# A change to a kernel

A Trainium2 kernel in Tile. Each change is traced through the code before it is run; then its result is given, and at the end why.

## The inputs

From the reference program:

~~~python
D_MODEL = 1024
BATCH = 1
SEQ = 1024
DEPTH = 1
D_RNN = 1024
N_LRU_BLOCKS = 16
LRU_BLOCK = D_RNN // N_LRU_BLOCKS
CONV_WIDTH = 4
LRU_C = 8.0
ATTN_GROUPS = ((128, 1), (512, 4), (2048, 16))
N_GROUPS = len(ATTN_GROUPS)
HEADS_PER_GROUP = 4
HEAD_DIM = 128
ATTN_WIDTH = N_GROUPS * HEADS_PER_GROUP * HEAD_DIM
ATTN_OUT_WIDTH = HEADS_PER_GROUP * HEAD_DIM
ROPE_DIM = HEAD_DIM // 4
ROPE_THETA = 500000.0
Q_BLOCK = 128
N_BRANCHES = 2
D_FF = ((8 * D_MODEL // 3 + 255) // 256) * 256
IN_WIDTH = 2 * D_RNN + 3 * ATTN_WIDTH + N_BRANCHES * D_MODEL
EPS = 1e-6
NEG = -1e30
kernel_name = "hawk_dilated_attn_hybrid_block"
_drawn_inputs = setup_inputs
def setup_inputs(seed: int = 0) -> dict:
    key = jax.random.key(seed)
    ks = jax.random.split(key, 24)
    f32 = jnp.float32
    def nrm(k, shape, fan_in):
        return jax.random.normal(k, shape, f32) * (fan_in ** -0.5)
    def gain(k):
        return 1.0 + 0.02 * jax.random.normal(k, (DEPTH, D_MODEL), f32)
    x = jax.random.normal(ks[0], (BATCH, SEQ, D_MODEL), f32)
    offset = jax.random.randint(ks[1], (BATCH, 1), 0, 4096, dtype=jnp.int32)
    positions = offset + jnp.arange(SEQ, dtype=jnp.int32)[None, :]
    u = jax.random.uniform(ks[2], (DEPTH, D_RNN), f32, 0.9, 0.999)
    a_base = u ** (1.0 / LRU_C)
    lru_lambda = jnp.log(a_base) - jnp.log1p(-a_base)
    return {
        "x": x,
        "positions": positions,
        "pre_mix_norm": gain(ks[3]),
        "w_in": nrm(ks[4], (DEPTH, D_MODEL, IN_WIDTH), D_MODEL),
        "conv_w": nrm(ks[5], (DEPTH, CONV_WIDTH, D_RNN), CONV_WIDTH),
        "conv_b": 0.01 * jax.random.normal(ks[6], (DEPTH, D_RNN), f32),
        "w_rg": nrm(ks[7], (DEPTH, N_LRU_BLOCKS, LRU_BLOCK, LRU_BLOCK), LRU_BLOCK),
        "b_rg": 0.01 * jax.random.normal(ks[8], (DEPTH, D_RNN), f32),
        "w_ig": nrm(ks[9], (DEPTH, N_LRU_BLOCKS, LRU_BLOCK, LRU_BLOCK), LRU_BLOCK),
        "b_ig": 0.01 * jax.random.normal(ks[10], (DEPTH, D_RNN), f32),
        "lru_lambda": lru_lambda,
        "w_lru_proj": nrm(ks[11], (DEPTH, D_RNN, D_MODEL), D_RNN),
        "w_attn_proj": nrm(ks[12], (DEPTH, ATTN_OUT_WIDTH, D_MODEL), ATTN_OUT_WIDTH),
        "w_out": nrm(ks[13], (DEPTH, D_MODEL, D_MODEL), D_MODEL),
        "post_mix_norm": gain(ks[14]),
        "pre_ffn_norm": gain(ks[15]),
        "w_ffn_gate": nrm(ks[16], (DEPTH, D_MODEL, D_FF), D_MODEL),
        "w_ffn_up": nrm(ks[17], (DEPTH, D_MODEL, D_FF), D_MODEL),
        "w_ffn_down": nrm(ks[18], (DEPTH, D_FF, D_MODEL), D_FF),
        "post_ffn_norm": gain(ks[19]),
    }
def setup_inputs(seed=0):
    import zlib
    import numpy as np
    out = dict(_drawn_inputs(seed))
    spreads = {}
    factors = {'b_rg': 8.0,
     'b_ig': 8.0,
     'post_mix_norm': 3.489,
     'pre_ffn_norm': 3.426,
     'post_ffn_norm': 4.918}
    for name, (base, spread) in spreads.items():
        noise = np.random.default_rng([zlib.crc32(name.encode()), seed]).standard_normal(out[name].shape)
        drawn = base * np.exp(spread * noise) if base else spread * noise
        out[name] = __import__('jax').numpy.asarray(drawn.astype(out[name].dtype))
    for name, factor in factors.items():
        out[name] = (out[name] * factor).astype(out[name].dtype)
    return out
~~~

## The kernel

This version passes the check below. Parts that the changes do not touch are left out, as marked.

~~~python
import math
from contextlib import ExitStack, contextmanager
import concourse.bass as bass
import concourse.tile as tile
from concourse import mybir
from concourse._compat import with_exitstack
F32 = mybir.dt.float32
F32R = mybir.dt.float32r
I32 = mybir.dt.int32
AF = mybir.ActivationFunctionType
OP = mybir.AluOpType
PSUM = bass.MemoryType.PSUM
DRAM = bass.MemoryType.DRAM
S = 1024
D = 1024
KT = D // 128
NT = S // 128
NH = 4
NG = 3
DFF = 2816
NF = DFF // 128
EPS = 1e-6
NEG = -1e30
LRU_C = 8.0
QSCALE = 128 ** -0.5
WARM = 16
PRE = 4
# ... lines 28 to 30 left out
HB = (0, 1, 10, 19)
STEPS = tuple((s.split()[0], int(s.split()[1])) for s in "s0 0,e0 2,s1 2,e1 3,st 3,s2 3,e2 5,w2 6,mg 5,w1 6,v0 7,m0 8,a0 8,a1 8,w0 10,a2 11,a3 12,a4 14,a5 14".split(","))
STEPS0 = tuple((s.split()[0], int(s.split()[1])) for s in "s0 -3,e0 -3,s1 -2,e1 -2,st 0,s2 -1,e2 -1,mg 1,w2 1,w1 1,m0 4,w0 5,v0 -1,a0 4,a1 4,a2 5,a3 8,a4 8,a5 8".split(","))
EP0 = 178
EARLYA = ((188, (-3,)),)
EARLYW = ((185, 0), (189, 1))
UT = 2
EARLYP = {6: (0,), 7: (1,)}
ORDER = [(s[0], int(s[1])) for s in "t6 h1 p2 p3 x5 h0 t7 x6 x4 h2 x7 h3".split()]
# ... lines 40 to 43 left out
V_CB, V_BR, V_BI, V_LAM, V_CW, V_GP, V_END = 0, 8, 16, 24, 32, 64, 72
C_ID, C_M, C_M2, C_INV, C_SGN, C_END = 0, 128, 384, 512, 513, 514
def two_pi_parts():
    import numpy as np
    c1 = np.floor(2 * np.pi * 2 ** 9) / 2 ** 9
    c2 = np.floor((2 * np.pi - c1) * 2 ** 22) / 2 ** 22
    c3 = 2 * np.pi - c1 - c2
    return float(c1), float(c2), float(c3)
@with_exitstack
def block(ctx, tc, a, out):
    nc = tc.nc
    V, A, G, T = nc.vector, nc.scalar, nc.gpsimd, nc.tensor
    const = ctx.enter_context(tc.tile_pool(name="const", bufs=1))
    sm = ctx.enter_context(tc.tile_pool(name="sm", bufs=2))
    wctx = ExitStack()
    wp = wctx.enter_context(tc.tile_pool(name="wp", bufs=3, reuse_waits="tile"))
    vctx = ExitStack()
    vp = vctx.enter_context(tc.tile_pool(name="vp", bufs=2, reuse_waits="tile"))
    xctx = ExitStack()
    xf = xctx.enter_context(tc.tile_pool(name="xf", bufs=1, reuse_waits="tile"))
    rctx = ExitStack()
    w0p = rctx.enter_context(tc.tile_pool(name="w0p", bufs=2, reuse_waits="tile"))
    sctx = ExitStack()
    sp = sctx.enter_context(tc.tile_pool(name="sp", bufs=1, reuse_waits="tile"))
    bp = None
    hctx = ExitStack()
    hp = hctx.enter_context(tc.tile_pool(name="hp", bufs=4, side="right", reuse_waits="tile"))
    pp = ctx.enter_context(tc.tile_pool(name="pp", bufs=8, space=PSUM))
    dp = ctx.enter_context(tc.tile_pool(name="dp", bufs=1, space=DRAM))
    def b4(name, dt=F32, shape=(128, 1024)):
        return bp.tile(list(shape), dt, name=name, tag="b4")
    def ps(name="ps"):
        return pp.tile([128, 512], F32, name=name, tag="ps")
    def f(t):
        return t.bitcast(F32)
    def split(src, hi, lo, he=None, le=None):
        if he is G:
            G.tensor_scalar(hi, src, 1.0, 0.0, op0=OP.mult, op1=OP.add)
        else:
            A.activation(hi, src, AF.Copy)
        (le or V).tensor_sub(lo, src, f(hi))
    last_ld = [None]
    def load(dst, src):
        if last_ld[0] is None:
            last_ld[0] = nc.sync.dma_start(dst, src)
        else:
            with tc.issue_after(last_ld[0].ins):
                last_ld[0] = nc.sync.dma_start(dst, src)
    def wraw(name="wraw", shape=(128, 1024)):
        return wp.tile(list(shape), F32, name=name, tag="wraw", bufs=2)
    def load_split(src, hi, lo, he=None, le=None, raw=None):
        raw = raw or wraw()
        load(raw, src)
        split(raw, hi, lo, he, le)
    def wunit(src, n=1024, he=None, le=None, raw=None):
        hi = wp.tile([128, n], F32R, name="whi", tag="whi")
        lo = wp.tile([128, n], F32R, name="wlo", tag="wlo")
        load_split(src, hi, lo, he, le, raw and raw("wr"))
        return hi, lo
    def h_tiles(name):
        ts = [hp.tile([128, 4, 1024], F32R, name=f"{name}{u}", tag="h16") for u in range(2)]
        return ts, [ts[k // 4][:, k % 4, :] for k in range(KT)]
    def mm3(o, terms, first=True, last=True):
        n = len(terms)
        for i, (lh, ll, rh, rl) in enumerate(terms):
            T.matmul(o, lh, rh, start=(first and i == 0), stop=False)
            T.matmul(o, lh, rl, start=False, stop=False)
            T.matmul(o, ll, rh, start=False, stop=(last and i == n - 1))
    def gain_bc(ap, name, eng=None, mk=None):
        t = (mk or b4)(name)
        (eng.dma_start if eng else load)(t, bass.AP(tensor=ap.tensor, offset=ap.offset, ap=[[0, 128], [1, D]]))
        return t
    warm = sm.tile([128, 1], F32, name="warm", bufs=1)
    V.memset(warm, 1.0)
    A.activation(warm, warm, AF.Sqrt)
    epsc = sp.tile([128, 1], F32, name="epsc")
    V.memset(epsc, EPS)
    gneg, gpos = (sp.tile([128, 8], F32, name=n) for n in ("gneg", "gpos"))
    wz = sp.tile([128, 640], F32R, name="wz")
    V.memset(f(wz), 0.0)
    ones = sp.tile([128, 128], F32, name="ones")
    V.memset(ones, 1.0)
    pw = ps("pw")
    def keep_warm(n):
        for i in range(n):
            T.matmul(pw, wz[:, 0:128], wz[:, 128:640], start=True, stop=True)
    keep_warm(WARM)
    A.dma_start(gpos, a["vecs"][:, V_GP:V_END])
    cst = const.tile([128, C_END], F32, name="cst")
    A.dma_start(cst, a["consts"])
    vec = const.tile([128, V_GP], F32, name="vec")
# ... lines 135 to 138 left out
    def vcol(base, i):
        return vec[:, base + i:base + i + 1]
    last_act = [None]
    last_dve = [None]
    last_rb = [None]
    def rstd_of(ss):
        v = sm.tile([128, 1], F32, name="rv", bufs=4)
        V.tensor_scalar(v, ss, 1.0 / D, EPS, op0=OP.mult, op1=OP.add)
        s = sm.tile([128, 1], F32, name="rs", bufs=4)
        last_act[0] = A.activation(s, v, AF.Sqrt)
        r = sm.tile([128, 1], F32, name="rr", bufs=4)
        V.reciprocal(r, s)
        q = sm.tile([128, 1], F32, name="rq", bufs=4)
        V.scalar_tensor_tensor(q, r, v, r, op0=OP.mult, op1=OP.mult)
        V.tensor_scalar(q, q, -0.5, 1.5, op0=OP.mult, op1=OP.add)
        o = sm.tile([128, 1], F32, name="ro", bufs=4)
        last_dve[0] = V.tensor_mul(o, r, q)
        return o
    def norm_rows(src, gain, xn=None):
        if xn is None:
            xn = b4("xn")
        ss = sm.tile([128, 1], F32, name="ss", bufs=4)
        A.activation(xn, src, AF.Square, accum_out=ss)
        V.scalar_tensor_tensor(xn, src, rstd_of(ss), gain, op0=OP.mult, op1=OP.mult)
        return xn
    def nat(t, g):
        if g == 0:
            return t
        if g == 1:
            return t.rearrange("p (n i r) -> p n r i", n=2, r=4)
        return t.rearrange("p (m j) -> p j m", j=8)
    def srt(t, g):
        if g == 0:
            return t
        if g == 1:
            return t.rearrange("p (n r i) -> p n r i", n=2, r=4)
        return t.rearrange("p (j m) -> p j m", j=8)
    def half_in(p, g):
        if g == 0:
            return p
        if g == 1:
            return p.rearrange("p (i r) -> p r i", r=4)
        return p.rearrange("p (m j) -> p j m", j=8)
    def half_out(t, g, u):
        if g < 2:
            v = t[:, 512 * u:512 * u + 512]
            return v if g == 0 else v.rearrange("p (r i) -> p r i", r=4)
        return t.rearrange("p (j m) -> p j m", j=8)[:, :, 64 * u:64 * u + 64]
    def w_terms(w, k_, xh, xl, u, base=0):
        wh, wl = w
        c = slice(512 * u, 512 * u + 512)
        return [(wh[:, base + 128 * k:base + 128 * k + 128], wl[:, base + 128 * k:base + 128 * k + 128],
                 xh[k][:, c], xl[k][:, c]) for k in range(k_)]
    class Quad:
        pool = up = X = None
        P1B, W4 = 2, 1
        NAMES = dict(P1="b11", P2="b21", P6="t2", P7="t3", P5="t1", P3="b22", P4="t4")
        w = None
        def __init__(self, src, out, start=None, done=None):
            self.src, self.out, self.start, self.done = src, out, start, done
        def unit(self, src, names):
            hi = wp.tile([128, 1024], F32R, name="whi", tag="whi")
            lo = wp.tile([128, 1024], F32R, name="wlo", tag="wlo")
            split(src, hi, lo)
            for s, n in enumerate(names):
                c = slice(512 * s, 512 * s + 512)
                self.w[n] = hi[:, c], lo[:, c]
        def raw(self, s, name=None):
            if name:
                raw = Quad.pool.tile([128, 1024], F32, name=name)
            else:
                raw = wp.tile([128, 1024], F32, name="wraw", tag="wraw", bufs=2)
            load(raw, self.src[s])
            return raw
        def pre(self, name=None):
            self.w = {}
            self.unit(self.raw(0, name), ("P1", "P2"))
        def prep(self, first=None):
            r0, r1 = self.raw(0), self.raw(1)
            lo_, hi_ = slice(0, 512), slice(512, 1024)
            sa = Quad.pool.tile([128, 1024], F32, name="sa")
            sb = Quad.pool.tile([128, 1024], F32, name="sb")
            E = first or G
            E.tensor_add(sb[:, lo_], r1[:, lo_], r1[:, hi_])
            E.tensor_sub(sa[:, lo_], sb[:, lo_], r0[:, lo_])
            E.tensor_sub(sa[:, hi_], r0[:, lo_], r1[:, lo_])
            E.tensor_sub(sb[:, hi_], r0[:, hi_], sa[:, lo_])
            if self.w is None:
                self.w = {}
                self.unit(r0, ("P1", "P2"))
            self.unit(sa, ("P6", "P7"))
            self.unit(sb, ("P5", "P3"))
            h4 = Quad.pool.tile([128, 512], F32R, name="w4h", bufs=Quad.W4)
            l4 = Quad.pool.tile([128, 512], F32R, name="w4l")
            split(r1[:, hi_], h4, l4)
            self.w["P4"] = h4, l4
        def mm(self, p):
            bank = ps("pq")
            wh, wl = self.w[p]
            xh, xl = Quad.X[self.NAMES[p]]
            mm3(bank, [(wh[:, 128 * k:128 * k + 128], wl[:, 128 * k:128 * k + 128],
                        xh[:, k, :], xl[:, k, :]) for k in range(4)])
            return bank
        def start_mm(self):
            self.b = self.mm("P1"), self.mm("P2")
        def keep(self):
            self.p1 = Quad.pool.tile([128, 512], F32, name="p1", bufs=Quad.P1B)
            A.activation(self.p1, self.b[0], AF.Copy)
        def head(self):
            self.start_mm()
            self.keep()
        def first(self):
            if self.start:
                self.start()
            self.out(0, 0, self.b[1], self.p1)
        def body(self):
            def plus(bank, x):
                y = Quad.up.tile([128, 512], F32, name="uw", bufs=3)
                V.tensor_add(y, bank, x)
                return y
            u2 = plus(self.mm("P6"), self.p1)
            yield
            w = plus(self.mm("P5"), u2)
            yield
            self.out(0, 1, self.mm("P3"), w)
            yield
            bank = self.mm("P7")
            self.out(1, 1, bank, w)
            v = plus(bank, u2)
            yield
            self.out(1, 0, self.mm("P4"), v)
            if self.done:
                self.done()
            yield
    def run_quads(quads, pre, tick=None, first=None):
        quads[0].prep(first)
        for j in range(pre):
            quads[j].first()
        for j, q in enumerate(quads):
            if j + 1 < len(quads):
                quads[j + 1].prep()
            for _ in q.body():
                if tick:
                    tick()
            if pre <= j + 1 < len(quads):
                quads[j + 1].head()
                if tick:
                    tick()
                quads[j + 1].first()
                if tick:
                    tick()
    rtd = dp.tile([NG, 2, 16, S], F32, name="rtd")
    lv = const.tile([128, 6, 8], F32, name="lv")
    y, e, s_, s2, ac, c8 = (lv[:, i, :] for i in range(6))
    nc8 = e
    def decay_rates():
        lam = vec[:, V_LAM:V_LAM + 8]
        V.scalar_tensor_tensor(e, lam, -1.0, lam, op0=OP.mult, op1=OP.min)
        A.activation(e, e, AF.Exp)
        V.tensor_scalar(y, lam, -1.0, 0.0, op0=OP.mult, op1=OP.max)
        V.tensor_scalar(s2, e, 2.0, None, op0=OP.add)
        V.reciprocal(s_, s2)
        V.tensor_mul(s_, s_, e)
        V.tensor_mul(s2, s_, s_)
        V.tensor_scalar(ac, s2, 1.0 / 17, None, op0=OP.mult)
        for d in (15, 13, 11, 9, 7, 5, 3):
            V.scalar_tensor_tensor(ac, ac, 1.0 / d, s2, op0=OP.add, op1=OP.mult)
        V.scalar_tensor_tensor(ac, ac, 1.0, s_, op0=OP.add, op1=OP.mult)
        V.scalar_tensor_tensor(c8, ac, 2.0, y, op0=OP.mult, op1=OP.add)
        V.tensor_scalar(c8, c8, LRU_C, None, op0=OP.mult)
        V.tensor_scalar(nc8, c8, -1.0, None, op0=OP.mult)
    VT = {}
    vd = dp.tile([2, NG, S, 256], F32, name="vd")
    def v_block(pr, g, u):
        if g == 0:
            return vd[pr, g, 512 * u:512 * u + 512].rearrange("(p t) n -> p t n", t=4)
        if g == 1:
            return vd[pr, g, 512 * u:512 * u + 512].rearrange("(i r) n -> i r n", r=4)
        return vd[pr, g].rearrange("(i r) n -> i r n", r=8)[:, 4 * u:4 * u + 4]
    hth, hTh = h_tiles("hth")
    htl, hTl = h_tiles("htl")
    LO, HI = slice(0, 512), slice(512, 1024)
    def xq(name, shape=(128, 1024)):
        return xf.tile(list(shape), F32, name=name, tag="x", bufs=10)
    X = [xq("x", (128, 2, 512)) for _ in range(10)]
    xt = dict(zip(((0, 0), (0, 1), (1, 2), (1, 3), (2, 0), (2, 1), (1, 0), (1, 1), (0, 2), (0, 3)), X))
    x2 = [xt[2, j] for j in range(2)]
    def pair(ts, j, h):
        return ts[j // 2][:, 2 * (j % 2):2 * (j % 2) + 2, 512 * h:512 * h + 512]
    def x_load(h, j):
        load(xt[h, j], a["xT"][256 * j:256 * j + 256, 512 * h:512 * h + 512].rearrange("(k p) n -> p k n", p=128))
    W0, R0, XN = [], [], []
    def w0_load(j):
        R0.append(wraw() if j < 2 else w0p.tile([128, 1024], F32, name="w0r", tag="w0r"))
        load(R0[j], a["w_v0"][j])
    def w0_split(j):
        if j < 3:
            hi = wp.tile([128, 1024], F32R, name="whi", tag="whi")
            lo = wp.tile([128, 1024], F32R, name="wlo", tag="wlo")
        else:
            hi = sp.tile([128, 1024], F32R, name="w0h")
            lo = sp.tile([128, 1024], F32R, name="w0l")
        for k, c in enumerate((LO, HI)):
            gk = gpos[:, 2 * j + k:2 * j + k + 1]
            G.tensor_scalar(hi[:, c], R0[j][:, c], gk, 1.0, op0=OP.mult, op1=OP.mult)
            last_dve[0] = V.scalar_tensor_tensor(lo[:, c], R0[j][:, c], gk, f(hi[:, c]), op0=OP.mult, op1=OP.subtract)
        W0.append([t.rearrange("p (k n) -> p k n", n=512) for t in (hi, lo)])
    def put(h, j):
        hi = pair(hth, j, h)
        last_act[0] = A.activation(hi, xt[h, j], AF.Copy)
        last_dve[0] = V.tensor_sub(pair(htl, j, h), xt[h, j], f(hi))
    def row_load(t):
        XN.append(sp.tile([128, 1024], F32, name="xn", bufs=4))
        load(XN[t], a["x"][128 * t:128 * t + 128, :])
    def squares(t, ss):
        sq = sp.tile([128, 1024], F32, name="sq")
        last_act[0] = A.activation(sq, XN[t], AF.Square, accum_out=ss[:, t % 4:t % 4 + 1])
    def rates(ss):
        s = sp.tile([128, 4], F32, name="rs4", bufs=2)
        last_act[0] = A.activation(s, ss, AF.Sqrt, bias=epsc, scale=1.0 / D)
        r = sp.tile([128, 4], F32, name="rr4", bufs=2)
        V.reciprocal(r, s)
        e = sp.tile([128, 4], F32, name="re4", bufs=2)
        V.scalar_tensor_tensor(e, ss, D * EPS, r, op0=OP.add, op1=OP.mult)
        V.scalar_tensor_tensor(e, e, 1.0 / D, r, op0=OP.mult, op1=OP.mult)
        V.scalar_tensor_tensor(e, e, -3.0, r, op0=OP.add, op1=OP.mult)
        V.tensor_scalar(r, e, -0.5, None, op0=OP.mult)
        dg = sp.tile([128, 4, 128], F32, name="dg")
        for t in range(4):
            last_dve[0] = V.tensor_scalar(dg[:, t], ident, e[:, t:t + 1], None, op0=OP.mult)
        rb = ps("prb")
        last_rb[0] = T.matmul(rb, ones, dg.rearrange("p t n -> p (t n)"), start=True, stop=True)
        return r, rb
    def normed(h, j, rb):
        for k in range(2):
            x = xt[h, j][:, k]
            V.scalar_tensor_tensor(x, x, gneg[:, 2 * j + k:2 * j + k + 1], rb, op0=OP.mult, op1=OP.mult)
    def v0_mm(bk, h, j):
        def mm(k, t, i):
            c = slice(512 * h + 128 * t, 512 * h + 128 * t + 128)
            x, w = ((hTh, 0), (hTh, 1), (hTl, 0))[i]
            T.matmul(bk[t], x[k][:, c], W0[j][w][:, k % 2], start=(k == 0 and i == 0), stop=(k == KT - 1 and i == 2))
        if j == 0 and h == 0:
            for i in range(3):
                for k in range(2):
                    for t in range(4):
                        mm(k, t, i)
        else:
            for k in range(2 * j, 2 * j + 2):
                for t in range(4):
                    for i in range(3):
                        mm(k, t, i)
    def v0_out(bk, h, r):
        vs = sp.tile([128, 4, 512], F32, name="vs0")
        for t in range(4):
            A.activation(vs[:, t, :], bk[t], AF.Copy, scale=r[:, t:t + 1])
        for pr in range(2):
            G.dma_start(v_block(pr, 0, h), vs[:, :, 256 * pr:256 * pr + 256])
    def x_diff(n):
        for j in range(2):
            b11, b12, b21, b22 = (xt[h, 2 * u + j] for u in range(2) for h in range(2))
            o, p, q = dict(t1=(b11, b12, b11), t2=(x2[j], b22, b11), t4=(b21, b21, x2[j]), t3=(b12, b22, b12))[n]
            last_dve[0] = V.tensor_sub(o, p, q)
    for j in range(4):
        x_load(0, j)
        w0_load(j)
    for t in range(4):
        row_load(t)
    for j in range(2):
        x_load(1, j)
    for t in range(4, NT):
        row_load(t)
    for j in range(2, 4):
        x_load(1, j)
    V.tensor_scalar(gneg, gpos, -0.5, None, op0=OP.mult)
    bk0 = [ps("pv") for _ in range(4)]
    ss = [sp.tile([128, 4], F32, name=f"ss{h}") for h in range(2)]
    for j in range(4):
        if j == 0:
            w0_split(j)
            with tc.issue_after(last_dve[0].ins):
                put(0, j)
        else:
            with tc.issue_after(last_dve[0].ins):
                put(0, j)
                w0_split(j)
        if j < 3:
            v0_mm(bk0, 0, j)
    for t in range(4):
        squares(t, ss[0])
    r0, rb = rates(ss[0])
    with tc.issue_after(last_rb[0].ins):
        v0_mm(bk0, 0, 3)
    for j in range(2):
        put(1, j)
    for t in range(4, NT):
        squares(t, ss[1])
    with tc.issue_after(last_act[0].ins):
        for j in range(2, 4):
            put(1, j)
    for j in range(4):
        normed(0, j, rb)
    bk1 = [ps("pv") for _ in range(4)]
    v0_mm(bk1, 1, 0)
    r1, rb = rates(ss[1])
    with tc.issue_after(last_act[0].ins):
        v0_out(bk0, 0, r0)
    with tc.issue_after(last_rb[0].ins):
        v0_mm(bk1, 1, 1)
    v0_mm(bk1, 1, 2)
    v0_mm(bk1, 1, 3)
    with tc.issue_after(last_dve[0].ins):
        for j in range(4):
            normed(1, j, rb)
        for j in range(4):
            put(0, j)
    v0_out(bk1, 1, r1)
    sctx.close()
    tctx = ExitStack()
    tp = tctx.enter_context(tc.tile_pool(name="tp1", bufs=1, side="right", reuse_waits="tile"))
    X1 = {n: [tp.tile([128, 4, 512], F32R, name=f"{n}{s}1") for s in "hl"] for n in ("t1", "t3", "t4")}
    X1["b11"] = hth[0][:, :, LO], htl[0][:, :, LO]
    X1["t2"] = hth[0][:, :, HI], htl[0][:, :, HI]
    X1["b21"] = hth[1][:, :, LO], htl[1][:, :, LO]
    X1["b22"] = hth[1][:, :, HI], htl[1][:, :, HI]
    def x_split(n, src):
        for j in range(2):
            c = slice(2 * j, 2 * j + 2)
            A.activation(X1[n][0][:, c], src[j], AF.Copy)
            last_dve[0] = V.tensor_sub(X1[n][1][:, c], src[j], f(X1[n][0][:, c]))
    def x_sums(t, fl, x2c, X, names):
        c0 = slice(128 * t - 512, 128 * t - 384)
        c1 = slice(128 * t, 128 * t + 128)
        b11, b12 = fl[0][:, :, c0], fl[0][:, :, c1]
        b21, b22 = fl[1][:, :, c0], fl[1][:, :, c1]
        def put(n, src):
            if n in names:
                hi, lo = X[n][0][:, :, c0], X[n][1][:, :, c0]
                A.activation(hi, src, AF.Copy)
                V.tensor_sub(lo, src, f(hi))
        def diff(o, p, q):
            G.tensor_sub(o, p, q)
            return o
        put("t1", diff(b11, b12, b11))
        put("t2", diff(x2c, b22, b11))
        put("t4", diff(b21, b21, x2c))
        put("t3", diff(b12, b22, b12))
        put("b22", b22)
    def rope_tables():
        whole = [xq("rot") for _ in range(3)]
        pos_i, ang, nn, nh, tmp = (whole[i // 2][:, 384 * (i % 2):384 * (i % 2) + 384] for i in range(5))
        pos_i = pos_i.bitcast(I32)
        pos = a["positions"]
        A.dma_start(pos_i.rearrange("p (g n) -> p g n", g=NG),
                    bass.AP(tensor=pos.tensor, offset=pos.offset, ap=[[384, 8], [0, 16], [1, 384]]))
        V.tensor_copy(ang, pos_i)
        c1, c2, c3 = two_pi_parts()
        MAGIC = 1.5 * 2 ** 23
        V.tensor_scalar(ang, ang, cst[:, C_INV:C_INV + 1], None, op0=OP.mult)
        V.tensor_scalar(nn, ang, 1.0 / (2 * math.pi), MAGIC, op0=OP.mult, op1=OP.add)
        V.tensor_scalar(nn, nn, -MAGIC, None, op0=OP.add)
        V.tensor_scalar(nh, nn, 2.0 ** -11, MAGIC, op0=OP.mult, op1=OP.add)
        V.tensor_scalar(nh, nh, -MAGIC, 2.0 ** 11, op0=OP.add, op1=OP.mult)
        V.tensor_sub(tmp, nn, nh)
        for cc, parts in ((c1, (nh, tmp)), (c2, (nh, tmp)), (c3, (nn,))):
            for part in parts:
                V.scalar_tensor_tensor(ang, part, -cc, ang, op0=OP.mult, op1=OP.add)
        V.tensor_scalar(ang, ang, -math.pi, math.pi, op0=OP.max, op1=OP.min)
        V.scalar_tensor_tensor(tmp, ang, -1.0, ang, op0=OP.mult, op1=OP.min)
        V.tensor_scalar(tmp, tmp, math.pi / 2, None, op0=OP.add)
        A.activation(nn, ang, AF.Sin)
        A.activation(nh, tmp, AF.Sin)
        for s, src in ((0, nh), (1, nn)):
            for g in range(NG):
                (A if s else nc.sync).dma_start(rtd[g, s].rearrange("f (b n) -> b f n", b=8), src[:, 128 * g:128 * g + 128])
    def v_mm(w, n):
        wh, wl = (t.rearrange("p (k n) -> p k n", n=256) for t in w)
        xh, xl = X1[n]
        bk = [ps("pv") for _ in range(2)]
        for q in range(4):
            mm3(bk[q // 2][:, 256 * (q % 2):256 * (q % 2) + 256],
                [(xh[:, k, 128 * q:128 * q + 128], xl[:, k, 128 * q:128 * q + 128], wh[:, k, :], wl[:, k, :])
                     for k in range(4)])
        return bk
    def v_split(src):
        hi = wp.tile([128, 1024], F32R, name="whi", tag="whi")
        lo = wp.tile([128, 1024], F32R, name="wlo", tag="wlo")
        A.activation(hi, src, AF.Copy)
        last_dve[0] = V.tensor_sub(lo, src, f(hi))
        return hi, lo
    def v_start(g):
        return [v_mm(wunit(a["w_v"][0, g - 1, u]), n) for u, n in enumerate(("b11", "b21"))]
    def v_raw(g):
        r = [None] * 5
        for n in (2, 0, 3, 4, 1):
            if g == 1:
                r[n] = xq("vr")
            elif n in (2, 3):
                r[n] = w0p.tile([128, 1024], F32, name="vr", tag="w0r")
            elif n == 1:
                r[n] = xq("vr")
            else:
                r[n] = wraw()
            if n < 4:
                load(r[n], a["w_v"][n // 2, g - 1, n % 2])
        return r
    def v_sums(r):
        a11, a12, a21, a22, s3 = r
        V.tensor_sub(s3, a11, a21)
        V.tensor_add(a21, a21, a22)
        last_dve[0] = V.tensor_sub(a11, a21, a11)
    def v_sum4(r):
        V.tensor_sub(r[1], r[1], r[0])
    def v_quad(g, b, nxt, r, late=(), w1=None):
        def add2(name, bk, x, y=None):
            if y is None:
                y = xq(name)
            for n, c in enumerate((LO, HI)):
                V.tensor_add(y[:, c], bk[n], x[:, c])
            return y
        def out(pr, u, bk, x):
            t = vp.tile([128, 4, 256], F32, name="vs")
            add2(None, bk, x, t.rearrange("p q n -> p (q n)"))
            G.dma_start(vd[pr, g, 512 * u:512 * u + 512].rearrange("(q p) n -> p q n", p=128), t)
        a11, a12, a21, a22, s3 = r
        p1 = xq("vp1")
        for n, c in enumerate((LO, HI)):
            A.activation(p1[:, c], b[0][n], AF.Copy)
        out(0, 0, b[1], p1)
        late = list(late)
        def split_and(src):
            w = v_split(src)
            if late:
                late.pop(0)()
            return w
        u2 = add2("vu", v_mm(w1 or split_and(a11), "t2"), p1)
        w = add2("vw", v_mm(split_and(a21), "t1"), u2)
        out(0, 1, v_mm(split_and(a12), "b22"), w)
        bk = v_mm(v_split(s3), "t3")
        out(1, 1, bk, w)
        v = add2("vw", bk, u2)
        b2 = v_mm(v_split(a22), "t4")
        if nxt:
            nb = v_start(nxt)
        out(1, 0, b2, v)
        return nb if nxt else None
    b = v_start(2)
    r = v_raw(2)
    x_diff("t1")
    x_diff("t2")
    with tc.issue_after(last_dve[0].ins):
        v_sums(r)
    with tc.issue_after(last_dve[0].ins):
        x_split("t2", x2)
    with tc.issue_after(last_dve[0].ins):
        w1 = v_split(r[0])
    with tc.issue_after(last_dve[0].ins):
        x_split("t1", [xt[0, 0], xt[0, 1]])
        put(1, 2)
        x_diff("t3")
        put(1, 3)
    def late_t3():
        with tc.issue_after(last_dve[0].ins):
            v_sum4(r2)
            x_split("t3", [xt[1, 0], xt[1, 1]])
    def late_t4():
        x_diff("t4")
        x_split("t4", [xt[0, 2], xt[0, 3]])
    r2 = r
    b = v_quad(2, b, 1, r, (late_t3, late_t4), w1)
    r = v_raw(1)
    v_sums(r)
    v_sum4(r)
    rope_tables()
    v_quad(1, b, None, r)
    kinds = {n: dp.tile([8, 128, S], F32, name=n + "d") for n in ("xr", "gr", "gl", "ga")}
    qkd = dp.tile([NG, NH, 2, 128, S], F32, name="qkd")
    ld = dp.tile([8, 128, S], F32, name="ld")
    def proj(w0, w1, fn, dst, g=0):
        def start():
            q.fb = [op1.tile([128, 1024], F32, name="fb", bufs=3) for _ in range(2)]
        def out(n, u, bank, add):
            t = q.fb[n]
            o = half_out(t, g, u)
            V.tensor_add(o, half_in(bank, g), half_in(add, g))
            if fn is not None:
                A.activation(o, o, fn)
        def done():
            for n in range(2):
                G.dma_start(dst[n], q.fb[n])
        q = Quad((w0, w1), out, start, done)
        return q
    def wpair(name, fn, i):
        k = {"xr": "w_xr", "gr": "w_gr", "gl": "w_g", "ga": "w_g"}[name]
        b = 2 * i + (8 if name == "ga" else 0)
        return proj(a[k][b], a[k][b + 1], fn, kinds[name][2 * i:2 * i + 2])
    q1 = []
    for i in range(4):
        q1 += [wpair("gr", AF.Gelu_apprx_tanh, i), wpair("xr", None, i)]
    for g in range(NG):
        for h in range(NH):
            q1.append(proj(a["w_q"][4 * g + h], a["w_k"][4 * g + h], None, qkd[g, h], g))
    for n in ("gl", "ga"):
        q1 += [wpair(n, AF.Sigmoid, i) for i in range(4)]
    Quad.X = X1
    def b2(name, dt=F32, shape=(128, 512)):
        return lp.tile(list(shape), dt, name=name, tag="b2")
    LW = {}
    def lru_a(cb, u):
        w = LW[cb, u] = {}
        xr = b2("xr_", F32, (128, 515))
        if u == 0:
            V.memset(xr[:, 0:3], 0.0)
            load(xr[:, 3:515], kinds["xr"][cb, :, 0:512])
        else:
            load(xr, kinds["xr"][cb, :, 509:1024])
        if u == 0:
            raw = b2("gwr", F32, (128, 256))
            load(raw, a["w_gate"][cb // 4, :, 256 * (cb % 4):256 * (cb % 4) + 256])
            gw = b2("gw", F32R)
            split(raw, gw[:, 0:256], gw[:, 256:512])
            LW[cb] = gw
        xc = w["xc"] = b2("xc")
        cw = [vec[:, V_CW + 8 * j + cb:V_CW + 8 * j + cb + 1] for j in range(4)]
        V.tensor_scalar(xc, xr[:, 3:515], cw[3], vcol(V_CB, cb), op0=OP.mult, op1=OP.add)
        for j in range(3):
            V.scalar_tensor_tensor(xc, xr[:, j:j + 512], cw[j], xc, op0=OP.mult, op1=OP.add)
        w["h"], w["l"] = b2("xch", F32R), b2("xcl", F32R)
        split(xc, w["h"], w["l"])
    def lru_b(cb, u):
        w, gw = LW[cb, u], LW[cb]
        gel = b2("gel_")
        load(gel, kinds["gr"][cb, :, 512 * u:512 * u + 512])
        r, i = b2("rt"), b2("it")
        for s, (dst, vb) in enumerate(((r, V_BR), (i, V_BI))):
            p = ps("pgt")
            mm3(p, [(gw[:, 128 * s:128 * s + 128], gw[:, 256 + 128 * s:384 + 128 * s], w["h"], w["l"])])
            A.activation(dst, p, AF.Sigmoid, bias=vcol(vb, cb))
        at_, a2 = b2("at_"), b2("a2_")
        A.activation(at_, r, AF.Exp, scale=nc8[:, cb:cb + 1])
        A.activation(r, r, AF.Tanh, scale=c8[:, cb:cb + 1])
        A.activation(a2, at_, AF.Square)
        V.scalar_tensor_tensor(a2, a2, 1.0, r, op0=OP.add, op1=OP.mult)
        A.activation(a2, a2, AF.Sqrt)
        if u == 0:
            V.memset(a2[:, 0:1], 1.0)
        G.tensor_mul(i, i, w["xc"])
        V.tensor_mul(i, i, a2)
        if u:
            V.scalar_tensor_tensor(i[:, 0:1], at_[:, 0:1], LW[cb, "c"], i[:, 0:1], op0=OP.mult, op1=OP.add)
        V.tensor_tensor_scan(i, at_, i, 0.0, op0=OP.mult, op1=OP.add)
        if u == 0:
            c = LW[cb, "c"] = sm.tile([128, 1], F32, name="carry", bufs=4)
            V.tensor_copy(c, i[:, 511:512])
        G.tensor_mul(i, i, gel)
        G.dma_start(ld[cb, :, 512 * u:512 * u + 512], i)
    RT = {}
    def rotate_load(g, u):
        c = slice(512 * u, 512 * u + 512)
        t = RT[g, u] = [b2(n) for n in ("rq1", "rq2", "rcs", "rsn")]
        for i in range(2):
            load(t[i], qkd[g, :, :, 16 * i:16 * i + 16, c].rearrange("h s p n -> (h s) p n"))
        for i in range(2):
            load(t[2 + i], rtd[g, i, :, c].unsqueeze(0).broadcast_to([8, 16, 512]))
    def rotate(g, u):
        t1, t2, cs, sn = RT.pop((g, u))
        m1, m2 = b2("rm1"), b2("rm2")
        V.tensor_mul(m1, t2, sn)
        V.tensor_mul(m2, t1, sn)
        V.tensor_mul(t1, t1, cs)
        V.tensor_mul(t2, t2, cs)
        V.tensor_sub(t1, t1, m1)
        V.tensor_add(t2, t2, m2)
        c = slice(512 * u, 512 * u + 512)
        for i, t in enumerate((t1, t2)):
            G.dma_start(qkd[g, :, :, 16 * i:16 * i + 16, c].rearrange("h s p n -> (h s) p n"), t)
    def late_rates():
        with tc.issue_after(last_dve[0].ins):
            decay_rates()
    todo = {1: [(late_rates, ())]}
    for n in range(16):
        pair, k = divmod(n, 4)
        unit = (2 * pair + k % 2, k // 2)
        todo.setdefault(LRU0 + LRUD * n, []).append((lru_a, unit))
        todo.setdefault(LRU0 + LRUD * n + 4, []).append((lru_b, unit))
    for n in range(6):
        todo.setdefault(ROPE0 + ROPED * (n - 1), []).append((rotate_load, (n // 2, n % 2)))
        todo.setdefault(ROPE0 + ROPED * n, []).append((rotate, (n // 2, n % 2)))
    clock = [0]
    def tick():
        clock[0] += 1
        for fn, args in todo.pop(clock[0], ()):
            fn(*args)
    for j in range(PRE1):
        q1[j].pre()
        q1[j].start_mm()
    rctx.close()
    xctx.close()
    vctx.close()
    fctx = ExitStack()
    actx, lctx, ectx = ExitStack(), ExitStack(), ExitStack()
    ap = actx.enter_context(tc.tile_pool(name="ap", bufs=2, reuse_waits="tile"))
    lp = lctx.enter_context(tc.tile_pool(name="lp", bufs=B2, reuse_waits="tile"))
    op1 = fctx.enter_context(tc.tile_pool(name="op1", bufs=1, side="right", reuse_waits="tile"))
    Quad.pool = Quad.up = fctx.enter_context(tc.tile_pool(name="qp", bufs=1, side="right", reuse_waits="tile"))
    QK = {}
    ep = None
    def fetch_qk(h, g):
        if (h, g) not in QK and h < NH:
            QK[h, g] = [ebuf("qk") for _ in range(2)]
            for s in range(2):
                load(QK[h, g][s], qkd[g, h, s])
    def ebuf(name):
        return ep.tile([128, 1024], F32, name=name, tag="e")
    PB = {}
    ST = {}
    def has_prev(g, tt):
        return (g == 0 and tt > 0) or (g == 1 and tt >= 4)
    def scores(h, g, i):
        fetch_qk(h, g)
        q, k = QK[h, g]
        if h not in ST:
            ST[h] = {"J": ap.tile([128, 2, 3, 8], F32, name="J")}
        if i == 0:
            ST[h]["mx", g] = ap.tile([128, 8], F32, name="mx", bufs=3)
            ST[h]["pb", g] = {}
        mx = ST[h]["mx", g]
        W = 128 if g == 2 else 256
# ... lines 767 to 788 left out
        for s, lo in enumerate(los):
            tt = per * i + s
            mk = mask2 if g == 2 else mask01[:, lo:]
            last_dve[0] = V.tensor_tensor_reduce(PB[h, g, tt][:, lo:], p[:, W * s + lo:W * s + W], mk, 1.0, -3.0e38,
                                   op0=OP.add, op1=OP.max, accum_out=mx[:, tt:tt + 1])
    def expo(h, g):
        J = ST[h]["J"]
        if g == 2:
            nm, dn = J[:, 0, 2, :], J[:, 1, 2, :]
        else:
            st = ap.tile([128, 2, 8], F32, name=f"st{g}")
# ... lines 800 to 812 left out
    def stats0(h):
        J = ST[h]["J"]
        p = ps("ptr")
        T.transpose(p[0:16, 0:128], ST[h][0].rearrange("p s t -> p (s t)"), ident)
        rw = ap.tile([16, 128], F32, name="rw", bufs=1)
        A.activation(rw, p[0:16, 0:128], AF.Copy)
        for s in range(2):
            A.dma_start(J[:, s, 0, :], rw[8 * s:8 * s + 8, :])
    def merge(h):
        J = ST[h]["J"]
        nM = ap.tile([128, 8], F32, name="nM")
        V.tensor_tensor(nM, J[:, 0, 0, :], J[:, 0, 1, :], op=OP.min)
        V.tensor_tensor(nM, nM, J[:, 0, 2, :], op=OP.min)
        e = ap.tile([128, 3, 8], F32, name="je")
        V.tensor_sub(e, nM[:, None, :].to_broadcast([128, 3, 8]), J[:, 0])
        A.activation(e, e, AF.Exp)
        w = ap.tile([128, 3, 8], F32, name="jw")
        V.tensor_mul(w, e, J[:, 1])
        z = ap.tile([128, 8], F32, name="jz")
# ... lines 832 to 835 left out
        rw = ap.tile([8, 128], F32, name="rwc", bufs=1)
        G.dma_start(rw, e[:, 0, :])
        c1 = ap.tile([128, 8], F32, name="cw1")
# ... lines 839 to 842 left out
    def merge0(h):
        p = ps("ptr")
        T.transpose(p[:, 0:8], ST[h]["c"][0], ident[0:8, 0:8])
        c0 = ap.tile([128, 8], F32, name="cw0")
        A.activation(c0, p[:, 0:8], AF.Copy)
        ST[h]["c"][0] = c0
    OT = {}
    def weigh(h, g):
        for tt in range(8):
            pbt = PB[h, g, tt]
            if g < 2 and not has_prev(g, tt):
                pbt = pbt[:, 128:]
            G.tensor_scalar(pbt, pbt, ST[h]["c"][g][:, tt:tt + 1], 1.0, op0=OP.mult, op1=OP.mult)
    def values(pr, g, u):
        if (pr, g, u) not in VT:
            VT[pr, g, u] = rbuf("vt", "r0" if g == 2 or (g == 1 and u) else "r2").rearrange("p (t n) -> p t n", n=256)
            load(VT[pr, g, u], v_block(pr, g, u))
        return VT[pr, g, u]
    def attend(h):
# ... lines 862 to 875 left out
        for job in jobs + [None]:
            if job is not None:
# ... lines 878 to 882 left out
                pts = ptp.tile([128, 512], F32, name="pts")
# ... lines 884 to 907 left out
    def at(c, fn, *args):
        plan.setdefault(c, []).append((fn, args))
    def run(gen, n):
        for _ in range(n):
            next(gen, None)
    def after(c):
        for fn, args in plan.pop(c, ()):
            fn(*args)
# ... lines 916 to 930 left out
    def open_ep():
        nonlocal ep
        lctx.close()
        ep = ectx.enter_context(tc.tile_pool(name="ep", bufs=6, reuse_waits="tile"))
    todo.setdefault(EP0, []).append((open_ep, ()))
    YL = {}
    def yl_weights(nb):
        YL[nb] = wunit(a["w_lp"][nb])
# ... lines 939 to 948 left out
    bp = bctx.enter_context(tc.tile_pool(name="bp", bufs=B4, reuse_waits="tile"))
    ptp = bctx.enter_context(tc.tile_pool(name="ptp", bufs=3, reuse_waits="tile"))
    hctx = ExitStack()
    rp = hctx.enter_context(tc.tile_pool(name="rp", bufs=1, side="right", reuse_waits="tile"))
    def rbuf(name, tag, dt=F32):
        return rp.tile([128, 1024], dt, name=name, tag=tag, bufs=4)
# ... lines 955 to 960 left out
    m1d = dp.tile([KT, 128, S], F32, name="m1d")
    mixd = dp.tile([KT, 128, S], F32, name="mixd")
    x1d = dp.tile([S, D], F32, name="x1d")
    def yl_fetch(nb):
        if nb < KT:
            if nb not in YL:
                YL[nb] = wunit(a["w_lp"][nb])
            YL[nb] = YL[nb], b4("mix")
            load(YL[nb][1], kinds["gl"][nb])
    def yl_chain(nb, u, half):
        w, mx = YL[nb]
        c = slice(512 * u, 512 * u + 512)
        if half == 0:
            YL["p"] = ps("py")
        py = YL["p"]
        mm3(py, w_terms(w, KT, lTh, lTl, u)[4 * half:4 * half + 4], half == 0, half == 1)
        if half:
            V.tensor_mul(mx[:, c], py, mx[:, c])
            if u:
                G.dma_start(m1d[nb], mx)
# ... lines 981 to 1010 left out
            py = ps("py")
# ... lines 1012 to 1019 left out
    xp_ = right.enter_context(tc.tile_pool(name="xp_", bufs=1, side="right", reuse_waits="tile"))
    XB = {n: [xp_.tile([128, 4, 512], F32R, name=f"{n}{s}") for s in "hl"] for n in ("b11", "b21")}
    h2ctx = ExitStack()
    h2p = h2ctx.enter_context(tc.tile_pool(name="h2p", bufs=1, side="right", reuse_waits="tile"))
    h2f = [h2p.tile([128, 4, 1024], F32, name=f"h2f{u}") for u in range(2)]
    wo = []
    G0 = 2
    def post_norm(bk, gain, resid, dst=None):
        y = b4("y")
        s2 = sm.tile([128, 2], F32, name="ss2", bufs=4)
        for n in range(2):
            A.activation(y[:, 512 * n:512 * n + 512], bk[n], AF.Square, accum_out=s2[:, n:n + 1])
        ss = sm.tile([128, 1], F32, name="ss", bufs=4)
# ... lines 1033 to 1043 left out
    XN = {}
    def e_post(t, bk):
        xt = ebuf("xt2")
        load(xt, a["x"][128 * t:128 * t + 128, :])
        y = post_norm(bk, gpm, xt)
        G.dma_start(x1d[128 * t:128 * t + 128, :], y)
        xn = None
        if t >= NT - 2:
            xn = wp.tile([128, 1024], F32, name="xnw", tag=("whi", "wlo")[t % 2])
        XN[t] = norm_rows(y, gpre, xn)
# ... lines 1054 to 1067 left out
    def mix_split(src, shape):
        hi = wp.tile(shape, F32R, name="mhi", tag="whi")
        lo = wp.tile(shape, F32R, name="mlo", tag="wlo")
        load_split(src, hi, lo, raw=wraw("mraw", shape))
        return hi, lo
    FO = {}
    def hidden(i):
        def start():
            FO[i] = op.tile([128, 4, 512], F32, name="fo", bufs=2)
        def gate(n, u, bank, add):
            g = FO[i][:, 2 * n + u, :]
            V.tensor_add(g, bank, add)
            A.activation(g, g, AF.Silu)
        def up(n, u, bank, add):
            g = FO[i][:, 2 * n + u, :]
            ut = op.tile([128, 512], F32, name="ut", bufs=UT)
            V.tensor_add(ut, bank, add)
            G.tensor_mul(g, g, ut)
        def sums():
            g = FO[i]
            s = op.tile([128, 3, 512], F32, name="fs", bufs=1)
            G.tensor_add(s[:, 0], g[:, 1], g[:, 3])
            G.tensor_sub(g[:, 1], g[:, 0], g[:, 1])
            G.tensor_sub(s[:, 1], s[:, 0], g[:, 0])
            G.tensor_sub(s[:, 2], g[:, 2], s[:, 1])
            G.dma_start(fd[i, :, 0:4], g)
            G.dma_start(fd[i, :, 4:7], s)
# ... lines 1095 to 1098 left out
    def pre(j):
        quads[j].pre((None, None, None, None)[j])
# ... lines 1101 to 1114 left out
    def mix_tile(t):
        return mix_split(mixd[:, :, 128 * t:128 * t + 128].rearrange("k p n -> p k n"), [128, KT, 128])
# ... lines 1117 to 1137 left out
    tp = left.enter_context(tc.tile_pool(name="tp", bufs=1, reuse_waits="tile"))
    fp = left.enter_context(tc.tile_pool(name="fp", bufs=1, reuse_waits="tile"))
    for n in ("t2", "t3", "t1", "b22", "t4"):
        XB[n] = [tp.tile([128, 4, 512], F32R, name=f"{n}{s}") for s in "hl"]
    Quad.pool, Quad.X, Quad.P1B, Quad.W4 = fp, XB, PRE, 2
    fd = dp.tile([NF // 2, 128, 7, 512], F32, name="fd")
    def x_cols(t):
        x2 = fp.tile([128, 512], F32, name="x2", bufs=2).rearrange("p (k n) -> p k n", k=4)
        x_sums(t, h2f, x2, XB, XB)
    for step, j in ORDER:
        {"p": pre, "h": lambda q: quads[q].head(), "t": e_turn, "x": x_cols}[step](j)
    h2ctx.close()
    octx = ExitStack()
    op = octx.enter_context(tc.tile_pool(name="op", bufs=1, side="right", reuse_waits="tile"))
    Quad.up = op
    run_quads(quads, PRE)
    LAST = 2
    LOOK = 2
    EARLY = 1
    NP = NF // 2
    GROUPS = [(0,)] + [(i, i + 1) for i in range(1, NP, 2)]
    def down(bk, t, i, w):
        ts = slice(128 * t, 128 * t + 128)
        ah, al, bh, bl = w
        o = bk[t]
        T.matmul(o, ah[:, ts], bh, start=(i == 0), stop=False)
        T.matmul(o, ah[:, ts], bl, start=False, stop=False)
        T.matmul(o, al[:, ts], bh, start=False, stop=(i == NP - 1))
    def four():
        return [ps("pd") for _ in range(4)]
    banks = four()
    for i in range(EARLY):
        raw = wp.tile([128, 1024], F32, name="wraw", tag="wraw", bufs=2)
        load(raw[:, LO], fd[i, :, 0])
        load(raw[:, HI], a["w_dn"][256 * i:256 * i + 128, LO])
        hi = wp.tile([128, 1024], F32R, name="whi", tag="whi")
        lo = wp.tile([128, 1024], F32R, name="wlo", tag="wlo")
# ... lines 1175 to 1181 left out
    yp = ctx.enter_context(tc.tile_pool(name="yp", bufs=1, reuse_waits="tile"))
    gl = ctx.enter_context(tc.tile_pool(name="gl", bufs=1, reuse_waits="tile"))
    ys = [[yp.tile([128, 1024], F32, name=f"y{u}{t}") for t in range(4)] for u in range(2)]
    gpf = yp.tile([128, 1024], F32, name="gpf")
    ya, yb = ys
    W = {}
    def w_down(g, odd, c):
        n = len(GROUPS[g])
        if (g, odd) not in W:
            W[g, odd] = gl.tile([128, n, 1024], F32, name="wd", tag=("we", "wo")[odd], bufs=len(GROUPS))
        r = 256 * GROUPS[g][0]
        load(W[g, odd][:, :, c], a["w_dn"][r:r + 256 * n, c].rearrange("(g o p) c -> o p g c", o=2, p=128)[odd])
    def fop(src, name, n):
        hi = gl.tile([128, n, 512], F32R, name=name + "h", tag=name + "h", bufs=LOOK + 1)
        lo = gl.tile([128, n, 512], F32R, name=name + "l", tag=name + "l", bufs=LOOK + 1)
        split(src, hi, lo)
        return hi, lo
    def operands(p, g):
        i, n = GROUPS[g][0], len(GROUPS[g])
        ar = gl.tile([128, n, 512], F32, name="ar", tag="ar", bufs=2)
# ... lines 1202 to 1220 left out
    def square(y, n):
        c = slice(512 * n, 512 * n + 512)
        q = gl.tile([128, 512], F32, name="sq", tag="sq", bufs=2)
        A.activation(q, y[:, c], AF.Square, accum_out=SS[id(y)][:, n:n + 1])
    def gained(u, t, n):
        c, co = (slice(512 * k, 512 * k + 512) for k in (n, n ^ u))
        G.tensor_mul(ys[u][t][:, c], ys[u][t][:, c], gpf[:, co])
    def scale(u, t):
        s2 = SS[id(ys[u][t])]
        ss = sm.tile([128, 1], F32, name="ss", bufs=4)
        V.tensor_add(ss, s2[:, 0:1], s2[:, 1:2])
        RS[u, t] = rstd_of(ss)
    def finish(u, t):
        y = ys[u][t]
        tk = slice(512 * u + 128 * t, 512 * u + 128 * t + 128)
        xt = x1r.pop(0)
        r = RS[u, t]
        for n in range(2):
            c = slice(512 * n, 512 * n + 512)
            co = slice(512 * (n ^ u), 512 * (n ^ u) + 512)
            V.scalar_tensor_tensor(y[:, c], y[:, c], r, xt[:, co], op0=OP.mult, op1=OP.add)
            (nc.sync, A)[n].dma_start(out[tk, co], y[:, c])
    x1r = []
    def load_x1(q):
        x = gl.tile([128, 2, 1024], F32, name="x1r", tag="we", bufs=len(GROUPS))
        load(x, x1d[256 * q:256 * q + 256, :].rearrange("(g p) c -> p g c", p=128))
        x1r.extend(x[:, k] for k in range(2))
    SS, RS = {}, {}
    for y in ya + yb:
        SS[id(y)] = yp.tile([128, 2], F32, name="ssg", bufs=8)
# ... lines 1251 to 1275 left out
    BLOCK = {"P1": 0, "P2": 2, "P3": 6, "P6": 5, "P7": 1, "P5": 4, "P4": 3}
    steps = [(p, g) for p in BLOCK for g in range(EARLY if p == "P1" else 0, len(GROUPS))]
    ops = {}
    def fetch(n):
        if n < len(steps):
            ops[steps[n]] = operands(*steps[n])
# ... lines 1282 to 1311 left out
def _lay_out(i):
# ... lines 1313 to 1315 left out
    def nblocks(w):
        k, n = w.shape
        return np.ascontiguousarray(
            w.reshape(k // 128, 128, n // 128, 128).transpose(2, 1, 0, 3).reshape(n // 128, 128, k))
    def cols(v):
        return v.reshape(8, 128).T
    def token_orders(p):
        g1 = p.reshape(2, 128, 4).transpose(0, 2, 1)
        g2 = p.reshape(128, 8).T
        return np.ascontiguousarray(np.stack([v.reshape(8, 128) for v in (p, g1, g2)], axis=1))
# ... lines 1326 to 1363 left out
    c[:, C_INV] = np.tile(inv, 8)
    c[:, C_SGN] = np.tile(np.repeat(np.array([-1.0, 1.0], f32), 16), 4)
    o["consts"] = c
    return o
def INV_FREQ(np):
    return np.array([1, 0.440366596, 0.193922743, 0.0853971019, 0.0376060307, 0.0165604409, 0.00729266461, 0.00321144611, 0.00141421356, 0.000622772437, 0.000274248188, 0.000120769735, 5.31829573e-05, 2.34199997e-05, 1.03133852e-05, 4.54167048e-06], np.float32)
def kernel(**inputs):
# ... lines 1371 to 1377 left out
    for name, v in _lay_out(inputs).items():
        arrays[f"in_{name}"] = v
        args[name] = nc.dram_tensor(f"in_{name}", v.shape, _mybir.dt.from_np(v.dtype), kind="ExternalInput").ap()
    out = nc.dram_tensor("out", (S, D), _mybir.dt.float32, kind="ExternalOutput").ap()
    with _tile.TileContext(nc) as tc:
        block(tc, args, out)
    r = _run(nc, [arrays], core_ids=[0])
    return r.results[0]["out"].reshape(1, S, D)
~~~

## The check

Each version is built for the chip and then run in the instruction-level simulator with its race detector on. The run must end, and the outputs must be finite and agree with the reference within bounds. A version can fail by a data race, a semaphore race, a deadlock, NaN or inf, wrong values, a read of memory that it has not written, or a refusal by the build. The simulator fills memory that was never written with NaN and refuses most reads of bytes that still belong to an earlier tile. Tile gives a tile its slot at its first write; tiles of one tag take their slots in the order in which the code first writes them, while other ready work may be reordered; a deadlock over slots is found when the kernel is built.

## Change 1, to the kernel above

~~~diff
--- before.py
+++ after.py
@@ -597,13 +597,15 @@
         put(1, 2)
         x_diff("t3")
         put(1, 3)
+    early = last_dve[0].ins
     def late_t3():
         with tc.issue_after(last_dve[0].ins):
             v_sum4(r2)
             x_split("t3", [xt[1, 0], xt[1, 1]])
     def late_t4():
-        x_diff("t4")
-        x_split("t4", [xt[0, 2], xt[0, 3]])
+        with tc.issue_after(early):
+            x_diff("t4")
+            x_split("t4", [xt[0, 2], xt[0, 3]])
     r2 = r
     b = v_quad(2, b, 1, r, (late_t3, late_t4), w1)
     r = v_raw(1)
~~~

### Trace

1. The diff has one hunk with two edits.
- `early = last_dve[0].ins` captures a VectorE instruction after the fourth `issue_after` block. It adds no instruction, tile or tag.
- The body of `late_t4` is wrapped in `tc.issue_after(early)`. It touches `xt[0,2]`, `xt[0,3]`, `x2` (tag `x`, pool `xf`) and `X1["t4"]` (pool `tp1`). Shapes, indices and PSUM use are unchanged.

2. Which instruction is `early`? The block ends with `put(1, 2)`, `x_diff("t3")`, `put(1, 3)`. The `put` in scope is the outer `put(h, j)`; the one in `x_sums` is local to that function. Its last line is `last_dve[0] = V.tensor_sub(pair(htl, j, h), xt[h, j], f(hi))`. With h=1, j=3 this writes `htl[1][:, 2:4, 512:1024]` from `xt[1,3]`. It is a real VectorE instruction, `.ins` is valid on it, and it is traced before `v_quad` is called.

3. What gains an edge? `issue_after` adds a no-sync ordering edge from each instruction the block traces on the engine of `early`, which is VectorE.
- `x_diff("t4")`, j=0: `b21 = xt[0,2]`, so `xt[0,2] = xt[0,2] - x2[0]`. For j=1: `xt[0,3] = xt[0,3] - x2[1]`.
- `x_split("t4", ...)`, j=0: ScalarE copies into `X1["t4"][0][:, 0:2]`, then `V.tensor_sub` writes `X1["t4"][1][:, 0:2]`. For j=1 the columns are 2:4.

Four VectorE subtractions are held behind `early`. The two ScalarE copies get no new edge and keep their data dependency on `x_diff`.

4. When is `late_t4` traced? In `v_quad(2, ...)`, `w1` is given, so `w1 or split_and(a11)` skips the first `split_and`. `split_and(a21)` pops `late_t3` and `split_and(a12)` pops `late_t4`. Both positions are as before the change, so program order is the same. The second call, `v_quad(1, b, None, r)`, has an empty `late`.

5. Can the new edge close a dependency cycle? It points from later-traced instructions to an earlier-traced one. A cycle needs `early` to depend on a t4 instruction. `early` reads `xt[1,3]` and `hi`, and writes `htl[1]`. Its predecessors are `normed(1, 3)`, the ScalarE copy in `put(1, 3)`, earlier readers of that `htl[1]` region (`v0_mm(bk1, 1, 3)`), and the `v_split(r[0])` subtraction through the enclosing `issue_after`. All are traced before `late_t4`, so the edge runs with program order.

6. Can it close a cycle over slots? The question is whether anything ahead of `early` needs a slot that only t4 work frees. Tag `x` has `bufs=10`, and `X` fills all ten. `v_raw(2)` asks for an eleventh with `r[1] = xq("vr")`, whose load waits for a release.
- `xt[0,2]` and `xt[0,3]` are released after `x_split("t4")`; `x2` after `x_diff("t4")` and `x_split("t2")`.
- The chain to `early` passes through `v_sums(r)`, which touches `a11 = r[0]`, `a21 = r[2]`, `a22 = r[3]`, `s3 = r[4]`. These are `wraw` and `w0r` tiles; `a12 = r[1]` is not used there.
- `w1 = v_split(r[0])` needs `whi`/`wlo` slots, freed by matmuls on `W0` and on the `v_start(2)` weights against `b11` and `b21`. None reads t4.
- The load of `r[1]` is last in the order (2, 0, 3, 4, 1), so it blocks no load `early` needs.

The first tag-`x` tiles to free are `xt[0,0]` and `xt[0,1]` after `x_split("t1")`, `xt[1,2]` after `put(1, 2)` and `x_diff("t3")`, and `xt[1,3]` after `early` itself. These four cover `vr`, `vp1`, `vu` and the first `vw` without t4. `early` therefore completes with no release from t4.

7. Do the values change? `x_diff("t4")` overwrites `xt[0,2]` and `xt[0,3]` in place. Their earlier readers are `put(0, 2)` and `put(0, 3)`, which fill `b21`; Tile tracks that write-after-read from tile history and the edge removes none of it. `x2` is written by `x_diff("t2")` before the read. `X1["t4"]` is written in all four k columns before `v_mm(v_split(a22), "t4")` reads it. The arithmetic is identical.

8. Is `last_dve` altered for later users? `x_diff` and `x_split` still set it to the same instructions, and `v_split(s3)` and later calls overwrite it. `late_rates` sees what it saw before.

9. Neighbours on VectorE: the four subtractions may now land later in the queue. Their two SBUF inputs are full 128-partition tiles starting at partition 0, so both start in the same quadrant. That is outside the hang condition in the Trainium skill, "VectorE: DVE Perf Modes". A later release of four tag-`x` tiles only delays `xq` users traced afterwards, such as `v_raw(1)` and `rope_tables`.

10. Weighing: no read, write, allocation or operand is new, and only backward ordering edges are added. The riskiest effect is a slot deadlock on tag `x` from delaying the t4 releases. It is closed by `a11, a12, a21, a22, s3 = r` in `v_sums`, which leaves `a12` unused, and by `put(1, 3)` depending on nothing from t4. The version is expected to build, run and match the reference.

Verdict before the run: it passes the check (chance of passing: 93 in 100).

### Result

The version deadlocked.

~~~text
DeadlockException: Deadlock detected!
Tile x_129 (needed by I-629, InstTensorTensor from kernel.py::401) is waiting for a slot of tag 'x' (without tag= or offset=, a tile's tag is its name) of pool 'xf' (bufs=10); all of that tag's slots are held by vr_624, x_124, x_125, x_126, x_127, x_128, x_130, x_131, x_132, x_133.
If the tiles on a line above must be live at the same time, raise bufs= for their tag or give some of them another tag.
  line 1384, in kernel: with _tile.TileContext(nc) as tc:
~~~

## Trying a fix

Ten `x` slots are held by `vr_624` and nine `X` tiles. By position in `X`, `x_129` is `x2[1]`; nothing writes `x2` before `x_diff("t2")`. Thus step 6 miscounts: eight slots are taken when `v_raw(2)` first writes `vr`, the ninth. `x2[0]` gets the tenth and `x2[1]` waits. `v_sums`, both early `x_split` calls, `w1` and `early` are chained behind that waiting subtraction. Previously t4's j=0 work, needing only `x2[0]`, could release `xt[0, 2]`. Placing `x_diff("t4")` and `x_split("t4", ...)` under `issue_after(early)` closes the cycle. A repair must give both `x2` tiles slots before `vr`. Moving `v_raw(2)` after both diffs does so, keeps the new edge and avoids the unverified space of an eleventh buffer.

~~~diff
--- before.py
+++ after.py
@@ -584,7 +584,7 @@
         return nb if nxt else None
     b = v_start(2)
-    r = v_raw(2)
     x_diff("t1")
     x_diff("t2")
+    r = v_raw(2)
     with tc.issue_after(last_dve[0].ins):
         v_sums(r)
~~~

Both `x2` tiles now take slots nine and ten. `vr` waits for a release such as `xt[0, 0]` after `x_split("t1", ...)`, whose chain never uses `r[1]`. The loads of `r[2]`, `r[0]` and `r[3]` precede that of `r[1]`, so the delayed load cannot hold back `v_sums`. The risk is a later cycle because subsequent loads follow `vr`; the four releases before t4 serve `vr`, `vp1`, `vu` and the first `vw`. `last_dve` at `v_sums` is unchanged. Chance of passing: 88 in 100.

The patched version passed the check.

The run confirms that the build no longer deadlocks and that the outputs agree with the reference; the patched version was not run on a chip. The patch cures the fault and keeps the `early` edge on t4. It gives up an overlap: the load of `r[1]` now waits for a release of tag `x`, and loads traced later stand behind it. The printed code shows no second place to mend. The sentence above that a repair "must give both `x2` tiles slots before `vr`" is too strong: an eleventh buffer, or another tag for `vr`, would also leave `x2[1]` a slot if the space allows it; neither was run.

## Why change 1 failed

The rule is the builder's, as the check states it: a tile gets its slot at its first write, and tiles of one tag are first written in code order.

Before the change, these lines were protected by one release outside the `issue_after` chain: t4's j=0 half was free to run and give up `xt[0,2]` (read from the code). The exception comes during the build.

On a chip. The build stops while the instructions are being ordered, so no program exists and nothing reaches a chip.

The trace in hindsight. Step 6 asked the right question but counted slots at the `tile()` call, so it took `vr` for the tile that waits. The four tiles that it names as first to free all lie behind the write of `x2[1]`, so "`early` therefore completes with no release from t4" is false there. In the patched version `vr` does wait, and those four releases need nothing from t4.

Step 5 stopped at the `v_split(r[0])` subtraction. One link further back is `x_split("t2", x2)`, which reads `x2[1]`.

Step 10 closed the risk on `a12` being unused in `v_sums`. That is true but beside the point: `vr` held a slot and was not waiting for one. Its other ground, `put(1, 3)` "depending on nothing from t4", is false: `put(1, 3)` is behind the write of `x2[1]`, and with `vr` ahead of it only a t4 release could give `x2[1]` a slot.

Step 9 is false where it says that the later release "only delays `xq` users traced afterwards". It stops `x2[1]`, whose first write is traced before `late_t4`.

To carry over. When an added order, here an `issue_after` edge, holds back instructions that release tiles of a full tag, number that tag's tiles by first write in code order. For each tile that finds no free slot, check that enough releases for it and for the waiting tiles numbered before it do not lie behind its own write.
